# A change to a kernel

A Trainium2 kernel in raw Bass. Each change is traced through the code before it is run; then its result is given, and at the end why.

## The inputs

From the reference program:

~~~python
D_MODEL = 1024
BATCH = 1
SEQ = 128
DEPTH = 2
DEC_BATCH = 1
DEC_SEQ = 128
PAST_LEN = 128
GRID_W = 64
N_HEADS = 4
QK_NOPE = 128
QK_ROPE = 64
V_DIM = 128
Q_LORA = 384
KV_LORA = 256
POOL_W = 512
POOL_GROUPS = 4
POOL_WINDOWS = (2, 4, 8, 16)
POOL_CH = POOL_W // POOL_GROUPS
D_MIX = N_HEADS * V_DIM + POOL_W
D_IN = Q_LORA + KV_LORA + QK_ROPE + POOL_W
D_FF = 2816
N_EXPERTS = 8
TOP_K = 2
D_FF_EXPERT = 3584
N_DENSE = (DEPTH + 1) // 2
N_MOE = DEPTH // 2
ROPE_BASE = 10000.0
EPS = 1e-6
Q_BLOCK = 128
kernel_name = "hymba_mla_pool_prefix_dit_step"
_drawn_inputs = setup_inputs
def setup_inputs(seed: int = 0) -> dict:
    key = jax.random.key(seed)
    ks = iter(jax.random.split(key, 32))
    f32 = jnp.float32
    def nrm(shape, fan_in, mult=1.0):
        return jax.random.normal(next(ks), shape, f32) * (mult * fan_in ** -0.5)
    def gain(shape):
        return 1.0 + 0.02 * jax.random.normal(next(ks), shape, f32)
    return {
        "x_prompt": jax.random.normal(next(ks), (BATCH, SEQ, D_MODEL), f32),
        "x_sample": jax.random.normal(next(ks), (DEC_BATCH, DEC_SEQ, D_MODEL), f32),
        "c": jax.random.normal(next(ks), (DEC_BATCH, D_MODEL), f32),
        "cache_ckv": jax.random.normal(next(ks), (DEC_BATCH, DEPTH, PAST_LEN, KV_LORA), f32),
        "cache_kpe": jax.random.normal(next(ks), (DEC_BATCH, DEPTH, PAST_LEN, QK_ROPE), f32),
        "c_ctx": jax.random.normal(next(ks), (D_MODEL,), f32),
        "norm1_g": gain((DEPTH, D_MODEL)),
        "norm2_g": gain((DEPTH, D_MODEL)),
        "w_ada": nrm((DEPTH, D_MODEL, 6 * D_MODEL), D_MODEL, 0.5),
        "b_ada": 0.02 * jax.random.normal(next(ks), (DEPTH, 6 * D_MODEL), f32),
        "w_in": nrm((DEPTH, D_MODEL, D_IN), D_MODEL),
        "q_norm_g": gain((DEPTH, Q_LORA)),
        "kv_norm_g": gain((DEPTH, KV_LORA)),
        "w_uq": nrm((DEPTH, Q_LORA, N_HEADS * (QK_NOPE + QK_ROPE)), Q_LORA),
        "w_ukv": nrm((DEPTH, KV_LORA, N_HEADS * (QK_NOPE + V_DIM)), KV_LORA),
        "w_pool": nrm((DEPTH, POOL_GROUPS, POOL_CH, POOL_CH), POOL_CH),
        "pool_scale": gain((DEPTH, POOL_W)),
        "w_out": nrm((DEPTH, D_MIX, D_MODEL), D_MIX),
        "ffn_w_gate": nrm((N_DENSE, D_MODEL, D_FF), D_MODEL),
        "ffn_w_up": nrm((N_DENSE, D_MODEL, D_FF), D_MODEL),
        "ffn_w_down": nrm((N_DENSE, D_FF, D_MODEL), D_FF),
        "moe_w_router": nrm((N_MOE, D_MODEL, N_EXPERTS), D_MODEL),
        "moe_w_gate": nrm((N_MOE, N_EXPERTS, D_MODEL, D_FF_EXPERT), D_MODEL),
        "moe_w_up": nrm((N_MOE, N_EXPERTS, D_MODEL, D_FF_EXPERT), D_MODEL),
        "moe_w_down": nrm((N_MOE, N_EXPERTS, D_FF_EXPERT, D_MODEL), D_FF_EXPERT),
        "final_norm_g": gain((D_MODEL,)),
    }
def setup_inputs(seed=0):
    import zlib
    import numpy as np
    out = dict(_drawn_inputs(seed))
    spreads = {}
    factors = {'cache_kpe': 3.466,
     'norm1_g': 2.874,
     'norm2_g': 3.145,
     'q_norm_g': 7.433,
     'kv_norm_g': 2.89,
     'pool_scale': 5.742,
     'final_norm_g': 2.796}
    for name, (base, spread) in spreads.items():
        noise = np.random.default_rng([zlib.crc32(name.encode()), seed]).standard_normal(out[name].shape)
        drawn = base * np.exp(spread * noise) if base else spread * noise
        out[name] = __import__('jax').numpy.asarray(drawn.astype(out[name].dtype))
    for name, factor in factors.items():
        out[name] = (out[name] * factor).astype(out[name].dtype)
    return out
~~~

## The kernel

This version passes the check below. Parts that the changes do not touch are left out, as marked.

~~~python
import numpy as np
import concourse.bass as bass
from concourse import mybir
from contextlib import ExitStack
D = 1024
T = 128
DEPTH = 2
PAST = 128
GRID_W = 64
NH = 4
NOPE = 128
ROPE = 64
VD = 128
QL = 384
KL = 256
# ... lines 16 to 23 left out
KD = D // 128
KQ = QL // 128
KK = KL // 128
N2 = 2 * T
# ... lines 28 to 35 left out
PIECES = 7
CAP = 96
ROUNDS = -(-N2 // CAP)
# ... lines 39 to 55 left out
C_ID, C_ROT, C_COS, C_SIN, C_TRI, C_IOTA, C_CNT = (128 * i for i in range(7))
# ... lines 57 to 60 left out
def constants():
# ... lines 62 to 80 left out
    for g, w in enumerate(POOL_WINDOWS):
# ... lines 82 to 84 left out
DIRECT = ("cache", "uq", "ukv", "pool", "ada")
# ... lines 86 to 102 left out
def blocks_at(*place):
    return ADA_PLACES[place][0] if place in ADA_PLACES else ()
# ... lines 105 to 108 left out
def stream():
# ... lines 110 to 112 left out
    for l in range(DEPTH):
# ... lines 114 to 116 left out
        out += latents[:-2] + [("uq", l, 0), ("uq", l, 1)] + latents[-2:] + [("ukv", l, 0)]
# ... lines 118 to 129 left out
STREAM = stream()
ITEM = {x: n for n, x in enumerate(STREAM)}
N0 = len(STREAM)
MOE0 = -(-N0 // SLOTS) * SLOTS
PIECE0 = [2 * sum(x[0] not in DIRECT for x in STREAM[:n]) for n in range(N0 + 1)]
MP0 = PIECE0[N0]
def first(kind, l, j):
    return PIECE0[ITEM[kind, l, j]]
def end(kind, l, j):
    return PIECE0[ITEM[kind, l, j] + 1]
def within(kind, l, j):
    return PIECE0[min(ITEM[kind, l, j] + SLOTS + 1, N0)]
# ... lines 142 to 147 left out
for _n, _x in enumerate(STREAM):
    _count[_n % SLOTS] += 16 * TRANSFERS.get(_x[0], 1)
    ARRIVED.append(_count[_n % SLOTS])
DIRECT_USED = {("cache", 0): 1, ("uq", 0): 2, ("uq", 1): 2, ("ukv", 0): 3, ("pool", 0): 4}
# ... lines 152 to 155 left out
E_ITEM = {x: i for i, x in enumerate(EXPERT)}
# ... lines 157 to 163 left out
assert all(a // RING == (a + n - 1) // RING for a, n in zip(E_BEGIN, E_SIZE))
# ... lines 165 to 179 left out
def program(nc, ins, consts, y_prompt, y_sample, new_ckv, new_kpe):
# ... lines 181 to 186 left out
    AX = mybir.AxisListType
    SCALE = float(NOPE + ROPE) ** -0.5
    ctx = ExitStack()
    with ctx:
# ... lines 191 to 199 left out
        high = sb("high", 128, PIECES, PIECE, dt=f32r)
        low = sb("low", 128, PIECES, PIECE, dt=f32r)
# ... lines 202 to 204 left out
        xT = sb("xT", 128, KD, N2)
        sq = sb("sq", 128, KD, N2)
# ... lines 207 to 218 left out
        stat = sb("stat", 128, 64)
# ... lines 220 to 228 left out
            return int(np.prod(shape))
        def view(t, at, *shape):
            a = t[:, at:at + words(*shape)]
            if len(shape) == 1:
                return a
            names = "abcd"[:len(shape)]
            return a.rearrange(f"p ({' '.join(names)}) -> p {' '.join(names)}", **dict(zip(names, shape)))
        hx = sb("hx", 128, KD, 2, N2, dt=f32r)
        hid = sb("hid", 128, 2 * NH * 3 * 128)
        arena_at = place_at[0]
        arena = sb("arena", 128, 9216)
        assert place_at[0] <= nc.sbuf_usable_end, (place_at[0], nc.sbuf_usable_end)
        at = [0]
        def cut(*shape):
            at[0] += words(*shape)
            assert at[0] <= 9216, at[0]
            return view(arena, at[0] - words(*shape), *shape)
        xin = view(arena, 0, 2, D)
        vrow = view(arena, 2 * D, 2, 128)
        cqT = cut(KQ, N2)
        ckvT = cut(KK, T + T + PAST)
        kpe_raw = cut(N2)
# ... lines 251 to 263 stand in the diff
        poolT = sq[:, 0:NG, :]
        fsg, fh = view(hid, 0, 2, FC * 2), view(hid, 2 * FC * 2, 2, FC * 2)
        place_at[0] = arena_at
        fx = sb("fx", 128, 2, FC // 128, 2, N2, dt=f32r)
        place_at[0] = shared
        h2 = sb("h2", 128, 2, D)
        P = sb("P", 128, NE, 2, CAP)
        PT = sb("PT", 128, NE + 1, 2, 128, dt=f32r)
        PT_now = sb("PT_now", 128, 2, 128, dt=f32r)
        Yh = sb("Yh", 128, D, dt=f32r)
        Yl = sb("Yl", 128, D, dt=f32r)
        xg = sb("xg", 128, KD, CAP)
        eT = [sb(f"eT_{s}", 128, SG, E_WIDTH[s] // 32, 32) for s in range(NSTEP)]
        sg = sb("sg", 128, SG, 512)
        xt = sb("xt", 128, 2, D)
        fin = sb("fin", 128, D)
        assert place_at[0] <= nc.sbuf_usable_end, (place_at[0], nc.sbuf_usable_end)
        yout = h2
        spare = sq[:, :, :].rearrange("p k t -> p (k t)").rearrange("p (r n) -> p r n", r=4)
        gated, hm = spare[:, 0:2, :], spare[:, 2:4, :]
        squared_x = (sg[:, 0, :], sg[:, 1, :], sg[:, 2, :], hm[:, 0, :])
        Yt = cst[:, C_CNT:C_CNT + 512]
        gate = xT[:, :, :].rearrange("p k t -> p (k t)").rearrange("p (b d) -> p b d", b=2)
        ps = ctx.enter_context(nc.psum_tensor("ps", [128, 8, 512], f32))
# ... lines 288 to 303 left out
        k_ready, v_ready, s_done, nmx_ready, p_ready, pn_ready = (sem(x) for x in ("k_ready", "v_ready", "s_done", "nmx_ready", "p_ready", "pn_ready"))
        pT_done, pT_low_ready, pT_high_ready, o_done, oh_ready, ol_ready = (sem(x) for x in ("pT_done", "pT_low_ready", "pT_high_ready", "o_done", "oh_ready", "ol_ready"))
# ... lines 306 to 323 left out
        ident = cst[:, C_ID:C_ID + 128]
# ... lines 325 to 337 left out
        def raw_piece(n, half):
# ... lines 339 to 343 left out
            if kind == "in" and j == 2 and half:
                return a[:, :, 128:].rearrange("p k (o n) -> p k o n", o=1).to_broadcast([128, KD, 2, ROPE])
            return a[:, :, half * 128:(half + 1) * 128]
        def halves(q, like):
            for t in (high, low):
                a = t[:, q % PIECES, :]
# ... lines 350 to 353 left out
        def free(eng, n):
# ... lines 355 to 359 left out
            else:
                eng.wait_ge(low_ready, PIECE0[n + 1])
# ... lines 362 to 368 left out
        def _(sp):
            def by_rows(name):
                return ins[name].rearrange("l (k p) n -> l p k n", p=128)
            w = {x: by_rows(y) for x, y in (("ada", "w_ada"), ("in", "w_in"), ("uq", "w_uq"), ("ukv", "w_ukv"), ("out", "w_out"),
# ... lines 373 to 377 left out
            for n, (kind, l, j) in enumerate(STREAM):
# ... lines 379 to 389 left out
                elif kind == "uq":
                    a, b = ((0, 2), (2, KQ))[j]
                    sp.dma_start(slot(n, b - a, NH * (NOPE + ROPE)), w["uq"][l][:, a:b, :]).then_inc(s, 16)
                elif kind == "ukv":
                    sp.dma_start(slot(n, KK, NH * (NOPE + VD)), w["ukv"][l]).then_inc(s, 16)
# ... lines 395 to 403 left out
            def load(e, i):
# ... lines 405 to 407 left out
                one = slice(e, e + 1) if isinstance(e, int) else bass.ds(e, 1)
# ... lines 409 to 452 left out
            for b, to in enumerate((y_prompt, y_sample)):
# ... lines 454 to 457 left out
        def _(pool):
            step = Steps(pool, pool_step)
# ... lines 460 to 467 left out
            for l in range(DEPTH):
                pool.wait_ge(u_ready, l + 1)
                src = up
                for g, w in enumerate(POOL_WINDOWS):
# ... lines 472 to 475 left out
                    step(last)
                    cnt = cst[:, C_CNT + g * 128:C_CNT + (g + 1) * 128]
                    for b in range(2):
                        last = nc.gpsimd.tensor_tensor(poolT[:, g, b * T:(b + 1) * T], dst[:, g, b, PAD - w // 2:PAD - w // 2 + T], cnt, ALU.mult)
                    step(last)
# ... lines 481 to 484 left out
                    else:
                        step(last)
                    src = dst
        @block.scalar
        def _(act):
            step = Steps(act, act_step)
# ... lines 491 to 501 left out
            def upto(q_end):
                for q in range(split[0], min(q_end, MP0)):
                    n = next(n for n in range(N0) if PIECE0[n + 1] > q)
                    half = q - PIECE0[n]
                    if half == 0:
                        act.wait_ge(in_slot[n % SLOTS], ARRIVED[n])
                    if q >= PIECES:
                        act.wait_ge(pieces_used, q - PIECES + 1)
                    raw = raw_piece(n, half)
                    A(next(halves(q, raw)), raw, ACT.Copy).then_inc(high_ready, 1)
                    split[0] = q + 1
            AHEAD = PIECES - 1
# ... lines 514 to 527 left out
            def norm_b(t, halves_too=True):
# ... lines 529 to 536 left out
                for q in range(2 if halves_too else 0):
                    act.wait_ge((h_ready, h_last_ready)[q], t + 1)
                    A(hx[:, 4 * q:4 * q + 4, 0, :], hT[:, 4 * q:4 * q + 4, :], ACT.Copy).then_inc(hxh_ready, 1)
            def take_rows(m):
                act.wait_ge(ada_used, 2 * m + 2)
                if m >= 2:
                    act.wait_ge(modT_done, m - 1)
                A(mrow[:, m % 2, :], mod_rows_of(m), ACT.Copy).then_inc(mrow_ready, 1)
            for m in blocks_at("start", 0):
# ... lines 546 to 549 left out
                take_rows(m)
            def mixer(l):
                if l:
                    upto(min(first("in", l, 0) + AHEAD, within("down", 0, FSTEPS - 1)))
                    for m in blocks_at("start", l)[:1]:
                        squares(2 * l, range(4))
                        take_rows(m)
                    norm_a(2 * l)
                norm_b(2 * l)
                if l:
                    for m in blocks_at("start", l)[1:]:
                        take_rows(m)
                upto(end("in", l, 4))
                act.wait_ge(pieces_used, end("in", l, 2))
                A(cqT[:, 0:2, :], ps[:, 1, :], ACT.Copy)
                A(cqT[:, 2, :], ps[:, 2, 0:N2], ACT.Copy)
                A(kpe_raw, ps[:, 2, N2:2 * N2], ACT.Copy)
                step(A(rqk, ps[:, 3, :], ACT.Copy))
                A(sqqk[:, 0:KQ, :], cqT, ACT.Square)
                A(sqqk[:, KQ:, :], rqk, ACT.Square).then_inc(sqqk_ready, 1)
                upto(min(end("in", l, 4) + AHEAD, within("in", l, 4)))
                act.wait_ge(ssqk_done, l + 1)
                A(rtqk[:, 0:2], ps[:, 1, 0:2], ACT.Sqrt, scale=1.0 / QL, bias=eps[:, 0:1])
                A(rtqk[:, 2:4], ps[:, 1, 2:4], ACT.Sqrt, scale=1.0 / KL, bias=eps[:, 0:1]).then_inc(rtqk_ready, 1)
                for m in blocks_at("latents", l)[:-1]:
                    take_rows(m)
                act.wait_ge(direct_used, 4 * l + DIRECT_USED["uq", 0])
                A(qT[:, 0:2, :], ps[:, 4, :], ACT.Copy)
                A(qT[:, 2:4, :], ps[:, 5, :], ACT.Copy)
                A(qpe, ps[:, 3, :], ACT.Copy).then_inc(qraw_ready, 1)
                take_rows(blocks_at("latents", l)[-1])
                act.wait_ge(kv_done, 3 * l + 1)
                for h, b in enumerate((4, 5, 3, 1)):
# ... lines 583 to 606 stand in the diff
                A(kv_out[:, :], ps[:, 3, 0:KL + ROPE], ACT.Copy).then_inc(kv_out_ready, 1)
# ... lines 608 to 617 stand in the diff
                upto(end("gate", 0, 0) if l == 0 else MP0)
                norm_a(2 * l + 1)
                for m in gap[1:2]:
                    take_rows(m)
                if l:
                    act.wait_ge(xt_done, 1)
                    for b, half in ((0, 0), (1, 0), (0, 1)):
                        A(xt[:, b, 512 * half:512 * (half + 1)], ps[:, X_BANK[b, half], :], ACT.Copy).then_inc(xt_first_ready, 1)
                norm_b(2 * l + 1, l == 0)
                for m in gap[2:3]:
                    take_rows(m)
            mixer(0)
            for c in range(FSTEPS):
                upto(min(end("gate", 0, c) + AHEAD, within("gate", 0, c)))
                for m in blocks_at("norm", 0)[3:] if c == 0 else ():
                    take_rows(m)
                act.wait_ge(pieces_used, end("gate", 0, c))
                if c >= 2:
                    act.wait_ge(fh_ready, c - 1)
                A(fsg[:, c % 2, :], ps[:, 0, :], ACT.Silu).then_inc(fsg_ready, 1)
                for m in blocks_at("ffn", c):
                    take_rows(m)
                upto(min(end("up", 0, c) + AHEAD, within("up", 0, c)))
# ... lines 641 to 643 left out
                A(fx[:, c % 2, :, 0, :], fh[:, c % 2, :].rearrange("p (k t) -> p k t", t=N2), ACT.Copy).then_inc(fxh_ready, 1)
            mixer(1)
            act.wait_ge(gate_done, 2)
            for b, half in ((0, 0), (1, 1)):
                A(gate[:, b, 512 * half:512 * (half + 1)], ps[:, GATE_BANK[b, half], :], ACT.Copy).then_inc(gate_first_ready, 1)
            act.wait_ge(top2_ready, 1)
            A(stat[:, 26:28], stat[:, 24:26], ACT.Exp).then_inc(e1_ready, 1)
            act.wait_ge(e1_ready, 1)
            A(stat[:, 28:29], stat[:, 24:25], ACT.Silu).then_inc(esg_ready, 1)
            act.wait_ge(h2T_done, 1)
            act.dma_start(fin[:, :], ins["final_norm_g"].rearrange("(o n) -> o n", o=1).to_broadcast([128, D])).then_inc(fin_in, 16)
            A(h2[:, 0, 0:512], ps[:, 0, :], ACT.Copy)
            A(h2[:, 0, 512:1024], ps[:, 1, :], ACT.Copy)
            A(h2[:, 1, 0:512], ps[:, 2, :], ACT.Copy)
            A(h2[:, 1, 512:1024], ps[:, 3, :], ACT.Copy).then_inc(h2_ready, 1)
            def take_xg(n):
                act.wait_ge(gat_done, n)
                A(xg[:, 0:4, :], ps[:, GATHER_BANK, 0:4 * CAP].rearrange("p (k t) -> p k t", k=4), ACT.Copy).then_inc(xg_first_ready, 1)
            def take_Y(n, even=Y_even_ready, added=Y_ready, high_half=Yh_ready):
                A(Yh[0:CAP, 0:512], ps[0:CAP, 6, :], ACT.Copy).then_inc(high_half, 1)
                A(Yt[0:64, :], ps[0:64, 7, :], ACT.Copy).then_inc(even, 1)
                A(Yh[64:CAP, 512:1024], ps[96:128, 6, :], ACT.Copy).then_inc(high_half, 1)
                act.wait_ge(added, n)
                A(Yh[0:64, 512:1024], Yt[0:64, :], ACT.Copy).then_inc(high_half, 1)
            def experts(rnd):
# ... lines 669 to 672 left out
                def expert(e, begins=False, ends=False):
# ... lines 674 to 677 left out
                    for s, width in enumerate(E_WIDTH):
                        if begins:
                            act.wait_ge(PT_done, 2 * rnd + s + 1)
                            A(PT[0:CAP, 4 * s + 1:4 * s + 3, :, :], ps[0:CAP, PLACES_BANKS[0], :].rearrange("p (e b t) -> p e b t", e=2, b=2), ACT.Copy).then_inc(PT_first_ready, 1)
# ... lines 682 to 699 left out
            def square(r):
                b, half, _ = COMBINE_END[r]
                act.wait_ge(xt_end, r + 1)
                A(squared_x[r], xt[:, b, 512 * half:512 * (half + 1)], ACT.Square, accum_out=stat[:, 2 * b + half:2 * b + half + 1]).then_inc(yss_ready, 1)
# ... lines 704 to 713 left out
        def _(dve):
            step = Steps(dve, dve_step)
            V = nc.vector
            split = [0]
            AHEAD = PIECES - 1
            def upto(q_end):
                for q in range(split[0], min(q_end, MP0)):
                    n = next(n for n in range(N0) if PIECE0[n + 1] > q)
                    raw = raw_piece(n, q - PIECE0[n])
                    hi, lo = halves(q, raw)
                    dve.wait_ge(high_ready, q + 1)
                    V.tensor_tensor(lo, raw, hi, ALU.subtract).then_inc(low_ready, 1)
                    split[0] = q + 1
# ... lines 727 to 734 left out
            def norm_a(t, blocks=()):
                dve.wait_ge(rt_ready, t + 1)
                V.reciprocal(rt[:, :], rt[:, :]).then_inc(rs_ready, 1)
# ... lines 738 to 741 left out
                if t == 2 * DEPTH:
                    for k in range(KD):
                        V.scalar_tensor_tensor(hT[:, k, :], xT[:, k, :], vecT[:, V_FIN + k:V_FIN + k + 1], rs, ALU.mult, ALU.mult).then_inc(h_ready, 1)
                else:
                    for q in (1, 0):
                        x = slice(4 * q, 4 * q + 4)
                        V.tensor_tensor(hT[:, x, :], xT[:, x, :], rs.rearrange("p (o t) -> p o t", o=1).to_broadcast([128, 4, N2]), ALU.mult).then_inc(normed, 1)
                    dve.wait_ge(normed, 2 * t + 2)
            def norm_b(t, halves_too=True):
                l, i = divmod(t, 2)
                for k in range(KD // 2):
                    for b in range(2):
                        x = hT[:, k, b * T:(b + 1) * T]
                        last = V.tensor_scalar(x, x, amod[:, l, i, k, b:b + 1], mod[:, l, 24 * i + k, b:b + 1], ALU.mult, ALU.add)
                last.then_inc(h_ready, 1)
                if halves_too:
                    for q in range(2):
                        dve.wait_ge(hxh_ready, 2 * t + q + 1)
                        x = slice(4 * q, 4 * q + 4)
                        V.tensor_tensor(hx[:, x, 1, :], hT[:, x, :], hx[:, x, 0, :], ALU.subtract).then_inc(hx_ready, 1)
            def take_mod(m):
                l, j = divmod(m, ADA_ITEMS)
                dve.wait_ge(modT_done, m + 1)
                step(V.reduce_sum(msum[:, m % 2, :, :], mod_turned(m)[:, :, :, 0:2].rearrange("p q i c -> p q c i"), AX.X))
                bias = vecT[:, V_BADA + 48 * l + 4 * j:V_BADA + 48 * l + 4 * j + 4].rearrange("p (m o) -> p m o", o=1).to_broadcast([128, 4, 2])
                V.tensor_tensor(mod[:, l, 4 * j:4 * j + 4, :], msum[:, m % 2, :, :], bias, ALU.add).then_inc(mod_ready, 1)
            def take_amod(l, i):
                dve.wait_ge(mod_ready, l * ADA_ITEMS + 6 * i + 4)
                sc, vg = ((8, V_N1), (32, V_N2))[i]
                g = vecT[:, vg + KD * l:vg + KD * (l + 1)].rearrange("p (m o) -> p m o", o=1).to_broadcast([128, KD, 2])
                V.scalar_tensor_tensor(amod[:, l, i, :, :], mod[:, l, sc:sc + KD, :], 1.0, g, ALU.add, ALU.mult).then_inc(amod_ready, 1)
# ... lines 773 to 780 left out
            def residual(l, i, k, src):
                for b in range(2):
                    x = xT[:, k, b * T:(b + 1) * T]
                    last = V.scalar_tensor_tensor(x, src(k, b), mod[:, l, 24 * i + 16 + k, b:b + 1], x, ALU.mult, ALU.add)
# ... lines 785 to 788 left out
            def mixer(l):
                if l:
                    upto(min(first("in", l, 0) + AHEAD, within("down", 0, FSTEPS - 1)))
# ... lines 792 to 799 left out
                V.tensor_copy(ckvT[:, :, 2 * T:], ps[:, 3, 0:2 * PAST].rearrange("p (k t) -> p k t", k=KK))
# ... lines 801 to 804 left out
                upto(min(end("in", l, 4) + AHEAD, within("in", l, 4)))
# ... lines 806 to 813 left out
                V.reciprocal(rtqk[:, :], rtqk[:, :]).then_inc(rqk_ready, 1)
# ... lines 815 to 817 left out
                V.tensor_tensor(kpeT[:, T:2 * T], kpe_raw[:, T:2 * T], cst[:, C_COS:C_COS + T], ALU.mult)
                step(V.tensor_tensor(rope_t[:, 0, :], ps[:, 2, 0:T], cst[:, C_SIN:C_SIN + T], ALU.mult))
                V.tensor_tensor(kpeT[:, T:2 * T], kpeT[:, T:2 * T], rope_t[:, 0, :], ALU.add).then_inc(kpe_ready, 1)
                dve.wait_ge(rqk_done, l + 1)
                for m in range(KQ):
                    V.scalar_tensor_tensor(cqT[:, m, :], cqT[:, m, :], vecT[:, V_QG + KQ * l + m:V_QG + KQ * l + m + 1], ps[:, 3, 0:N2], ALU.mult, ALU.mult)
                for m in range(KK):
                    last = V.scalar_tensor_tensor(ckvT[:, m, 0:N2], rqk[:, m, :], vecT[:, V_KG + KK * l + m:V_KG + KK * l + m + 1], ps[:, 3, N2:2 * N2], ALU.mult, ALU.mult)
                last.then_inc(qkvn_ready, 1)
                for m in blocks_at("latents", l)[:-1]:
                    take_mod(m)
                dve.wait_ge(qpe_rot_done, l + 1)
                cos, sin = (cst[:, a:a + T].rearrange("p (o t) -> p o t", o=1).to_broadcast([128, 2, T]) for a in (C_COS, C_SIN))
                q2 = qpe
                V.tensor_tensor(q2[:, :, T:], q2[:, :, T:], cos, ALU.mult)
                step(V.tensor_tensor(rope_t, ps[:, 2, 0:N2].rearrange("p (j t) -> p j t", j=2), sin, ALU.mult))
                V.tensor_tensor(q2[:, :, T:], q2[:, :, T:], rope_t, ALU.add).then_inc(qpe_ready, 1)
                take_mod(blocks_at("latents", l)[-1])
                for i, b in enumerate((0, 6, 7)):
                    if i < 2:
                        dve.wait_ge(kv_done, 3 * l + 2 + i)
                    else:
                        dve.wait_ge(direct_used, 4 * l + DIRECT_USED["ukv", 0])
# ... lines 841 to 871 stand in the diff
                    upto(min(end("out", l, j) + AHEAD, within("out", l, j)))
                    if j == 2:
                        for m in blocks_at("out", l)[:-1]:
                            take_mod(m)
                    dve.wait_ge(pieces_used, end("out", l, j))
                    for m in (2 * j, 2 * j + 1):
                        residual(l, 0, m, lambda k, b: ps[:, k // 2, (k % 2) * N2 + b * T:(k % 2) * N2 + (b + 1) * T])
                for m in blocks_at("out", l)[-1:]:
                    take_mod(m)
                take_amod(l, 1)
                upto(end("gate", 0, 0) if l == 0 else MP0)
                gap = blocks_at("norm", l)
                norm_a(2 * l + 1, gap[:1])
                norm_b(2 * l + 1, l == 0)
                for m in gap[1:2]:
                    take_mod(m)
            mixer(0)
            for c in range(FSTEPS):
                if c == 0:
                    upto(end("up", 0, c))
                    for m in blocks_at("norm", 0)[2:3]:
                        take_mod(m)
                upto(min(end("up", 0, c) + AHEAD, within("up", 0, c)))
                dve.wait_ge(pieces_used, end("up", 0, c))
                dve.wait_ge(fsg_ready, c + 1)
                V.tensor_tensor(fh[:, c % 2, :], fsg[:, c % 2, :], ps[:, 1, :], ALU.mult).then_inc(fh_ready, 1)
                dve.wait_ge(fxh_ready, c + 1)
                dve.wait_ge(fh_ready, c + 1)
                V.tensor_tensor(fx[:, c % 2, :, 1, :], fh[:, c % 2, :].rearrange("p (k t) -> p k t", t=N2), fx[:, c % 2, :, 0, :], ALU.subtract).then_inc(fx_ready, 1)
                for m in blocks_at("norm", 0)[3:] if c == 0 else blocks_at("ffn", c):
                    take_mod(m)
                if c:
                    upto(min(end("down", 0, c - 1) + AHEAD, within("down", 0, c - 1)))
            upto(min(end("down", 0, FSTEPS - 1) + AHEAD, within("down", 0, FSTEPS - 1)))
            for k in range(KD):
# ... lines 907 to 910 left out
                residual(0, 1, k, lambda k, b: ps[:, 2 + k // 2, (k % 2) * N2 + b * T:(k % 2) * N2 + (b + 1) * T])
# ... lines 912 to 919 left out
            lg = stat[:, 32:48].rearrange("p (b e) -> p b e", b=2)
            step(V.tensor_copy(lg, ps[:, 4, 0:16].rearrange("p (b e) -> p b e", b=2)))
            for b in range(2):
                last = V.max(rt8[:, b, :], lg[:, b, :])
            step(last)
            for b in range(2):
                V.max_index(rti[:, b, :], rt8[:, b, :], lg[:, b, :])
            last = V.tensor_tensor(stat[:, 24:26], rt8[:, :, 1], rt8[:, :, 0], ALU.subtract)
            last.then_inc(top2_ready, 1)
            dve.wait_ge(top2_ready, 1)
            step(V.tensor_copy(stat[:, 48:52].rearrange("p (b j) -> p b j", b=2), rti[:, :, 0:2]))
            iota8 = cst[:, C_IOTA:C_IOTA + NE]
            for b in range(2):
                for j in range(2):
                    last = V.tensor_scalar(oh[:, j, b, :], iota8, stat[:, 48 + 2 * b + j:49 + 2 * b + j], None, ALU.is_equal)
            step(last)
            V.tensor_tensor(oh[:, 2, :, :], oh[:, 0, :, :], oh[:, 1, :, :], ALU.add).then_inc(sel_ready, 1)
            dve.wait_ge(e1_ready, 1)
            step(V.tensor_scalar(stat[:, 52:54], stat[:, 26:28], 1.0, None, ALU.add))
            step(V.reciprocal(stat[:, 52:54], stat[:, 52:54]))
            step(V.tensor_tensor(stat[:, 54:56], stat[:, 52:54], stat[:, 26:28], ALU.mult))
            for b in range(2):
                last = V.tensor_scalar(oh[:, 0, b, :], oh[:, 0, b, :], stat[:, 52 + b:53 + b], None, ALU.mult)
            step(last)
            for b in range(2):
                last = V.scalar_tensor_tensor(w_slot[:, b, 1:], oh[:, 1, b, :], stat[:, 54 + b:55 + b], oh[:, 0, b, :], ALU.mult, ALU.add)
            step(last)
            dve.wait_ge(rank_done, 1)
            step(V.scalar_tensor_tensor(oh[:, 0, :, :], ps[:, 5, 0:16].rearrange("p (b e) -> p b e", b=2), 1.0, oh[:, 2, :, :], ALU.add, ALU.mult))
            step(V.tensor_scalar(oh[:, 0, :, :], oh[:, 0, :, :], -1.0, None, ALU.add))
# ... lines 950 to 961 left out
            def count_over():
                step(V.reduce_max(stat[:, 56:57], ps[:, 5, 16:16 + NE], AX.X))
                step(V.tensor_scalar(stat[:, 57:58], stat[:, 56:57], OVER_LIMIT, None, ALU.is_gt))
                V.tensor_copy(over[:, :], stat[:, 57:58]).then_inc(over_ready, 1)
# ... lines 966 to 980 left out
            def weigh(e, n, r, combined=cmb_done, weighted=gated_ready, places=COMBINE):
# ... lines 982 to 984 left out
                V.scalar_tensor_tensor(gated[:, r % 2, :], ps[:, bank, :], w, gate[:, b, 512 * half:512 * (half + 1)], ALU.mult, ALU.mult).then_inc(weighted, 1)
# ... lines 986 to 994 left out
            def experts(rnd):
# ... lines 996 to 1002 left out
                def expert(e, begins=False, ends=False):
# ... lines 1004 to 1006 left out
                    for s, width in enumerate(E_WIDTH):
# ... lines 1008 to 1011 left out
                        for g in range(SG):
# ... lines 1013 to 1021 left out
                            V.tensor_tensor(hm[:, turn % 2, 0:width], sg[:, g, 0:width], ps[:, UP_BANKS[g], 0:width], ALU.mult).then_inc(eh_ready, 1)
# ... lines 1023 to 1037 left out
            def mean(b):
                dve.wait_ge(yss_ready, b + 3)
                V.tensor_scalar(rt[:, b:b + 1], stat[:, 2 * b:2 * b + 1], stat[:, 2 * b + 1:2 * b + 2], EPS * D, ALU.add, ALU.add).then_inc(yrt_ready, 1)
            def scaled(b):
                dve.wait_ge(yrt_ready, 2 * b + 2)
                V.reciprocal(rt[:, b:b + 1], rt[:, b:b + 1]).then_inc(yrs_ready, 1)
                dve.wait_ge(yrs_ready, b + 1)
                V.scalar_tensor_tensor(yout[:, b, :], xt[:, b, :], rt[:, b:b + 1], fin[:, :], ALU.mult, ALU.mult).then_inc(y_ready, 1)
# ... lines 1046 to 1054 left out
        def _(pe):
            mm = nc.tensor.matmul
            def arrived(kind, l, j):
                n = ITEM[kind, l, j]
                pe.wait_ge(in_slot[n % SLOTS], ARRIVED[n])
                return n
            def piece(q, k):
                pe.wait_ge(low_ready, q + 1)
                return tuple(t[:, q % PIECES, :].rearrange("p (k n) -> p k n", k=k) for t in (high, low))
            pe.wait_ge(small_in, 16 * 10)
            for a, r in ((0, 128), (1, V_B_ROWS)):
                last = nc.tensor.transpose(ps[:, 0, 128 * a:128 * a + r], vrow[0:r, a, :], ident[0:r, 0:r])
            last.then_inc(vecT_done, 1)
            pe.wait_ge(x_in, 32)
            for b in range(2):
                for k in range(KD):
                    last = nc.tensor.transpose(ps[:, 1 + 2 * b + k // 4, (k % 4) * 128:(k % 4 + 1) * 128], xin[:, b, k * 128:(k + 1) * 128], ident)
            last.then_inc(xT_done, 1)
            pe.wait_ge(ones_set, 1)
            def norm(t):
                if t == 0:
                    pe.wait_ge(vecT_ready, 1)
                for k in range(KD):
# ... lines 1078 to 1083 left out
                    if t == 2 * DEPTH - 1:
                        for b in range(2):
                            last = nc.tensor.transpose(ps[:, X_BANK[b, k // 4], k % 4 * 128:(k % 4 + 1) * 128], xT[:, k, b * T:(b + 1) * T], ident)
                        if k == KD - 1:
                            last.then_inc(xt_done, 1)
            def spread(t):
                pe.wait_ge(rs_ready, t + 1)
                for b in range(2):
                    last = mm(ps[:, 0, 256 + b * T:256 + (b + 1) * T], rt[:, b:b + 1].to_broadcast([128, 128]), ident, start=True, stop=True)
                last.then_inc(rs_done, 1)
            pe.wait_ge(silu_ready, 1)
            def mod_rows(m):
# ... lines 1096 to 1098 left out
                for half, (l, j) in enumerate(ada_items(m)):
# ... lines 1100 to 1104 left out
            def turn_mod(m):
# ... lines 1106 to 1109 left out
                for q in range(4):
                    last = nc.tensor.transpose(mod_turned(m)[:, q, :, :].rearrange("p i x -> p (i x)"), mrow[:, m % 2, q * 128:(q + 1) * 128], ident)
# ... lines 1112 to 1123 left out
            def project(out, q, order, waits=None):
                hi, lo = piece(q, KD)
                for n, k in enumerate(order):
# ... lines 1127 to 1132 left out
                    xh, xl = hx[:, k, 0, :], hx[:, k, 1, :]
# ... lines 1134 to 1137 left out
            def half_bank(bank, half):
                return ps[:, bank, half * N2:(half + 1) * N2]
            def direct(out, ws, x):
                for k, w in enumerate(ws):
                    last = mm(out, w, x[:, k, :], start=k == 0, stop=k == len(ws) - 1)
                return last
            def mixer(l):
# ... lines 1145 to 1157 left out
                for m in range(3):
                    last = nc.tensor.transpose(ps[:, 3, m * 128:(m + 1) * 128], cache[:, m, :], ident)
                last.then_inc(direct_used, 1)
                for i, (bank, half) in enumerate(((1, 0), (1, 1), (2, 0), (3, 0), (3, 1), (2, 1), (4, 0), (4, 1), (5, 0), (5, 1))):
# ... lines 1162 to 1167 left out
                for m in range(KQ + KK):
                    for b in range(2):
                        a = 2 * (m >= KQ) + b
                        last = mm(ps[:, 1, a:a + 1], sqqk[:, m, b * T:(b + 1) * T], ones[:, 0:1], start=m == 0 and b == 0, stop=m in (KQ - 1, KQ + KK - 1), skip_group_check=True)
# ... lines 1172 to 1178 left out
                for a in range(4):
                    last = mm(ps[:, 3, a * 128:(a + 1) * 128], rtqk[:, a:a + 1].to_broadcast([128, 128]), ident, start=True, stop=True)
# ... lines 1181 to 1185 left out
                w0 = slot(arrived("uq", l, 0), 2, NH * (NOPE + ROPE))
                w1 = slot(arrived("uq", l, 1), 1, NH * (NOPE + ROPE))
                wq = [w0[:, 0, :], w0[:, 1, :], w1[:, 0, :]]
                for h in range(NH):
                    a = h * (NOPE + ROPE)
                    direct(half_bank(4 + h // 2, h % 2), [w[:, a:a + NOPE] for w in wq], cqT)
                for h in range(NH):
                    a, pp = h * (NOPE + ROPE) + NOPE, slice(64 * (h % 2), 64 * (h % 2) + 64)
                    last = direct(ps[pp, 3, h // 2 * N2:(h // 2 + 1) * N2], [w[:, a:a + ROPE] for w in wq], cqT)
                last.then_inc(direct_used, 1)
                turn_mod(blocks_at("latents", l)[-2])
                mod_rows(blocks_at("latents", l)[-1])
                pe.wait_ge(qraw_ready, l + 1)
                pe.wait_ge(kpe_ready, l + 1)
                q2 = qpe
                mm(ps[:, 2, 0:N2], rot, q2[:, :, T:], start=True, stop=True).then_inc(qpe_rot_done, 1)
                turn_mod(blocks_at("latents", l)[-1])
                w = slot(arrived("ukv", l, 0), KK, NH * (NOPE + VD))
                for h, b in enumerate((4, 5, 3, 1)):
                    last = direct(ps[:, b, 0:3 * 128], [w[:, k, h * 256:h * 256 + NOPE] for k in range(KK)], ckvT)
                last.then_inc(kv_done, 1)
                wv = w.rearrange("p k (h n) -> p k h n", h=NH)
                pe.wait_ge(mod_ready, blocks_at("latents", l)[-1] + 1)
                for i, b in enumerate((0, 6, 7)):
                    for k in range(KK):
                        last = mm(ps[:, b, :], ckvT[:, k, i * 128:(i + 1) * 128], wv[:, k, :, NOPE:], start=k == 0, stop=k == KK - 1)
                    last.then_inc(kv_done if i < 2 else direct_used, 1)
                pe.wait_ge(k_ready, l + 1)
                pe.wait_ge(v_ready, l + 1)
                pe.wait_ge(qpe_ready, l + 1)
                for h in range(NH):
                    pp = slice(64 * (h % 2), 64 * (h % 2) + 64)
# ... lines 1218 to 1252 stand in the diff
                pe.wait_ge(pooledl_ready, l + 1)
                for m in range(KD):
                    if m == 4:
                        modulation(blocks_at("out", l))
                    if m == 6:
                        pe.wait_ge(kv_out_ready, l + 1)
                    project(half_bank(m // 2, m % 2), first("out", l, m // 2) + m % 2, OUT_ORDER)
                for m in blocks_at("out", l)[-1:]:
                    turn_mod(m)
                gap = blocks_at("norm", l)
                mod_rows(gap[0])
                norm(2 * l + 1)
                for m in gap[1:2]:
                    mod_rows(m)
                turn_mod(gap[0])
                spread(2 * l + 1)
                for m in gap[2:3]:
                    mod_rows(m)
                for m in gap[1:2]:
                    turn_mod(m)
                for m in gap[3:]:
                    mod_rows(m)
            mixer(0)
            def ffn_down(c):
                pe.wait_ge(fx_ready, c + 1)
                for k in range(FC // 128):
                    hi, lo = piece(first("down", 0, c) + k, 1)
                    xh, xl = fx[:, c % 2, k, 0, :], fx[:, c % 2, k, 1, :]
                    for m in range(KD):
                        o = half_bank(2 + m // 2, m % 2)
                        a, z = c == 0 and k == 0 and m % 2 == 0, c == FSTEPS - 1 and k == FC // 128 - 1
                        mc = slice(m * 128, (m + 1) * 128)
# ... lines 1285 to 1288 left out
            def ffn_down_last():
# ... lines 1290 to 1292 left out
                for m in range(KD):
                    o, mc = half_bank(2 + m // 2, m % 2), slice(m * 128, (m + 1) * 128)
                    for k, (hi, lo) in enumerate(parts):
# ... lines 1296 to 1303 left out
            for c in range(FSTEPS):
                for w, kind in enumerate(("gate", "up")):
# ... lines 1306 to 1322 left out
            for i, ((b, half), bank) in enumerate(GATE_BANK.items()):
                if bank == 0:
                    pe.wait_ge(normed, 2 * (2 * DEPTH - 1) + 2)
                for k in range(4 * half, 4 * half + 4):
                    row = mod[:, 1, 40 + k, b:b + 1].to_broadcast([128, 128])
                    last = mm(ps[:, bank, k % 4 * 128:(k % 4 + 1) * 128], row, ident, start=True, stop=True)
# ... lines 1329 to 1341 left out
            for b in range(2):
                for k in range(KD):
                    last = nc.tensor.transpose(ps[:, 2 * b + k // 4, (k % 4) * 128:(k % 4 + 1) * 128], hT[:, k, b * T:(b + 1) * T], ident)
# ... lines 1345 to 1360 left out
            def combine(n, turns=range(4), now=now_ready, halves_of_Y=(Yh_ready, Yl_ready), combined=cmb_done, weighted=gated_ready, places=COMBINE):
                for r in turns:
# ... lines 1363 to 1365 left out
                    if places == COMBINE:
                        if r == 2:
                            pe.wait_ge(weighted, 4 * n - 2)
                        for ready, parts in zip(halves_of_Y, (3, 2)):
                            pe.wait_ge(ready, parts * n)
                    else:
                        for ready, parts in zip(halves_of_Y, ((1, 3), (1, 2))):
                            pe.wait_ge(ready, parts[half])
                    for part, y in enumerate((Yh, Yl)):
# ... lines 1375 to 1379 left out
            def experts(rnd):
# ... lines 1381 to 1386 left out
                def turn_places(turn):
# ... lines 1388 to 1390 left out
                    for x in range(4):
                        e = 4 * turn + x
                        pe.wait_ge(P_ready, NE * rnd + e + 1)
                        for b in range(2):
                            c = (2 * (e % 2) + b) * 128
                            last = nc.tensor.transpose(ps[0:CAP, PLACES_BANKS[x // 2], c:c + 128], P[:, e, b, :], ident)
                    last.then_inc(PT_done, 1)
                def expert(e, begins=False, ends=False):
# ... lines 1399 to 1402 left out
                    def gate_up(s, kk):
# ... lines 1404 to 1406 left out
                        for g in range(SG):
# ... lines 1408 to 1411 left out
                            for t, bank in enumerate((GATE_BANKS[g], UP_BANKS[g])):
# ... lines 1413 to 1419 left out
                    def down(s, i):
# ... lines 1421 to 1423 left out
                        for n, (odd, g, half, bank, group) in enumerate(DOWN):
# ... lines 1425 to 1469 left out
def kernel(**inputs):
# ... lines 1471 to 1481 left out
    outs = [nc.dram_tensor(f"out_{i}", s, f32, kind="ExternalOutput").ap() for i, s in enumerate(_OUTS)]
# ... lines 1483 to 1485 left out
~~~

## The check

Each version is built for the chip and then run in the instruction-level simulator with its race detector on. The run must end, and the outputs must be finite and agree with the reference within bounds. A version can fail by a data race, a semaphore race, a deadlock, NaN or inf, wrong values, a read of memory that it has not written, or a refusal by the build. The simulator fills memory that was never written with NaN and refuses most reads of bytes that still belong to an earlier tile.

## Change 1, to the kernel above

~~~diff
--- before.py
+++ after.py
@@ -251,13 +251,12 @@
         kpeT = cut(T + T + PAST)
         sqqk = cut(KQ + KK, N2)
         rqk = cut(2, N2)
+        p = view(arena, at[0] - (KQ + KK + 2) * N2, NH, 3 * 128)
         qT = cut(NH, N2)
         qpe = cut(2, N2)
-        qq = arena[:, at[0] - (NH + 2) * N2:at[0]]
         rope_t = cut(2, T)
         kT = view(hid, 0, NH, 3 * 128)
         v = view(hid, NH * 3 * 128, 3, NH * VD)
-        p = qq.rearrange("p (h t) -> p h t", h=NH)
         pT = kT
         up = cut(NG, 2, TP)
         win = cut(2, NG * 2 * TP)
@@ -583,24 +582,26 @@
                     last = A(kT[:, h, :], ps[:, b, 0:3 * 128], ACT.Copy)
                 last.then_inc(k_ready, 1)
                 upto(min(PIECE0[ITEM["ukv", l, 0]] + PIECES, within("ukv", l, 0)))
-                act.wait_ge(nmx_ready, l + 1)
                 for h in range(NH):
+                    if h % 2 == 0:
+                        act.wait_ge(nmx_ready, 2 * l + h // 2 + 1)
                     for b, (a, z) in enumerate(((0, T), (T, 3 * T))):
                         last = A(p[:, h, a:z], ps[:, 4 + h, a:z], ACT.Exp, bias=stat[:, 8 + 2 * h + b:9 + 2 * h + b],
                                  scale=SCALE, accum_out=stat[:, 16 + 2 * h + b:17 + 2 * h + b])
-                last.then_inc(p_ready, 1)
+                    if h % 2:
+                        last.then_inc(p_ready, 1)
                 for m in blocks_at("softmax", l):
                     take_rows(m)
-                act.wait_ge(pT_done, l + 1)
-                A(pT[:, 0, :], ps[:, 1, 0:3 * 128], ACT.Copy)
-                A(pT[:, 1, :], ps[:, 2, 0:3 * 128], ACT.Copy).then_inc(pT_low_ready, 1)
+                act.wait_ge(pT_done, 2 * l + 1)
+                A(pT[:, 0, :], ps[:, 2, 0:3 * 128], ACT.Copy)
+                A(pT[:, 1, :], ps[:, 3, 0:3 * 128], ACT.Copy).then_inc(pT_low_ready, 1)
                 act.wait_ge(direct_used, 4 * l + DIRECT_USED["pool", 0])
                 for g in range(NG):
                     last = A(hx[:, NH + g, 0, :], ps[:, 6 + g // 2, (g % 2) * N2:(g % 2 + 1) * N2], ACT.Copy, scale=vecT[:, V_PS + NG * l + g:V_PS + NG * l + g + 1])
                 last.then_inc(pooledh_ready, 1)
-                act.wait_ge(o_done, l + 1)
-                A(hx[:, 0:2, 0, :], ps[:, 4, :].rearrange("p (h t) -> p h t", h=2), ACT.Copy)
-                A(hx[:, 2:4, 0, :], ps[:, 5, :].rearrange("p (h t) -> p h t", h=2), ACT.Copy).then_inc(oh_ready, 1)
+                for i in range(2):
+                    act.wait_ge(o_done, 2 * l + i + 1)
+                    A(hx[:, 2 * i:2 * i + 2, 0, :], ps[:, 4 + i, :].rearrange("p (h t) -> p h t", h=2), ACT.Copy).then_inc(oh_ready, 1)
                 act.wait_ge(kv_outT_done, l + 1)
                 if l:
                     act.wait_ge(stored, 32)
@@ -608,10 +609,11 @@
                 act.wait_ge(kv_out_ready, l + 1)
                 act.dma_start(new_ckv[0, l], kv_out[:, 0:KL]).then_inc(stored, 16)
                 act.dma_start(new_kpe[0, l], kv_out[:, KL:KL + ROPE]).then_inc(stored, 16)
-                for m in blocks_at("out", l):
-                    take_rows(m)
                 for j in range(4):
                     upto(min(end("out", l, j) + AHEAD, within("out", l, j)))
+                    if j == 0:
+                        for m in blocks_at("out", l):
+                            take_rows(m)
                     squares(2 * l + 1, (j,))
                 gap = blocks_at("norm", l)
                 take_rows(gap[0])
@@ -841,31 +843,35 @@
                     last = V.tensor_copy(v[:, i, :], ps[:, b, :])
                 last.then_inc(v_ready, 1)
                 upto(min(PIECE0[ITEM["ukv", l, 0]] + 4, within("ukv", l, 0)))
-                dve.wait_ge(s_done, l + 1)
                 mx = stat[:, 0:8].rearrange("p (h b) -> p h b", b=2)
-                V.reduce_max(mx[:, :, 0], ps[:, 4:8, 0:T], AX.X)
-                step(V.reduce_max(mx[:, :, 1], ps[:, 4:8, T:3 * T], AX.X))
-                V.tensor_scalar(stat[:, 8:16], stat[:, 0:8], -SCALE, None, ALU.mult).then_inc(nmx_ready, 1)
-                dve.wait_ge(p_ready, l + 1)
-                step(V.reciprocal(stat[:, 16:24], stat[:, 16:24]))
                 ri = stat[:, 16:24].rearrange("p (h b) -> p h b", b=2)
-                V.tensor_tensor(p[:, :, 0:T], p[:, :, 0:T], ri[:, :, 0:1].to_broadcast([128, NH, T]), ALU.mult)
-                V.tensor_tensor(p[:, :, T:], p[:, :, T:], ri[:, :, 1:2].to_broadcast([128, NH, 2 * T]), ALU.mult).then_inc(pn_ready, 1)
+                for i in range(2):
+                    hs = slice(2 * i, 2 * i + 2)
+                    dve.wait_ge(s_done, 2 * l + i + 1)
+                    V.reduce_max(mx[:, hs, 0], ps[:, 4 + 2 * i:6 + 2 * i, 0:T], AX.X)
+                    step(V.reduce_max(mx[:, hs, 1], ps[:, 4 + 2 * i:6 + 2 * i, T:3 * T], AX.X))
+                    V.tensor_scalar(stat[:, 8 + 4 * i:12 + 4 * i], stat[:, 4 * i:4 * i + 4], -SCALE, None, ALU.mult).then_inc(nmx_ready, 1)
+                for i in range(2):
+                    hs = slice(2 * i, 2 * i + 2)
+                    dve.wait_ge(p_ready, 2 * l + i + 1)
+                    step(V.reciprocal(stat[:, 16 + 4 * i:20 + 4 * i], stat[:, 16 + 4 * i:20 + 4 * i]))
+                    V.tensor_tensor(p[:, hs, 0:T], p[:, hs, 0:T], ri[:, hs, 0:1].to_broadcast([128, 2, T]), ALU.mult)
+                    V.tensor_tensor(p[:, hs, T:], p[:, hs, T:], ri[:, hs, 1:2].to_broadcast([128, 2, 2 * T]), ALU.mult).then_inc(pn_ready, 1)
                 for m in blocks_at("softmax", l)[:1]:
                     take_mod(m)
-                upto(min(PIECE0[ITEM["ukv", l, 0]] + PIECES, within("ukv", l, 0)))
-                dve.wait_ge(pT_done, l + 1)
-                V.tensor_copy(pT[:, 2, :], ps[:, 3, 0:3 * 128])
+                dve.wait_ge(pT_done, 2 * l + 2)
+                V.tensor_copy(pT[:, 2, :], ps[:, 1, 0:3 * 128])
                 V.tensor_copy(pT[:, 3, :], ps[:, 0, 0:3 * 128]).then_inc(pT_high_ready, 1)
                 for m in blocks_at("softmax", l)[1:]:
                     take_mod(m)
+                upto(min(PIECE0[ITEM["ukv", l, 0]] + PIECES, within("ukv", l, 0)))
                 dve.wait_ge(pooledh_ready, l + 1)
                 for g in range(NG):
                     last = V.scalar_tensor_tensor(hx[:, NH + g, 1, :], ps[:, 6 + g // 2, (g % 2) * N2:(g % 2 + 1) * N2],
                                                   vecT[:, V_PS + NG * l + g:V_PS + NG * l + g + 1], hx[:, NH + g, 0, :], ALU.mult, ALU.subtract)
                 last.then_inc(pooledl_ready, 1)
-                dve.wait_ge(oh_ready, l + 1)
                 for i in range(2):
+                    dve.wait_ge(oh_ready, 2 * l + i + 1)
                     last = V.tensor_tensor(hx[:, 2 * i:2 * i + 2, 1, :], ps[:, 4 + i, :].rearrange("p (h t) -> p h t", h=2), hx[:, 2 * i:2 * i + 2, 0, :], ALU.subtract)
                 last.then_inc(ol_ready, 1)
                 for j in range(4):
@@ -1218,35 +1224,41 @@
                     for b, (a, z) in enumerate(((0, T), (T, 3 * T))):
                         mm(ps[:, 4 + h, a:z], qT[:, h, b * T:(b + 1) * T], kT[:, h, a:z], start=True, stop=False)
                         last = mm(ps[:, 4 + h, a:z], q2[pp, h // 2, b * T:(b + 1) * T], kpeT[pp, a:z], start=False, stop=True)
-                last.then_inc(s_done, 1)
+                    if h % 2:
+                        last.then_inc(s_done, 1)
                 beside = blocks_at("softmax", l)
                 for m in beside:
                     mod_rows(m)
-                pe.wait_ge(p_ready, l + 1)
+                def turn_p(heads, banks):
+                    for h, b in zip(heads, banks):
+                        for i in range(3):
+                            last = nc.tensor.transpose(ps[:, b, i * 128:(i + 1) * 128], p[:, h, i * 128:(i + 1) * 128], ident)
+                    last.then_inc(pT_done, 1)
+                pe.wait_ge(pn_ready, 2 * l + 1)
+                turn_p((0, 1), (2, 3))
+                pe.wait_ge(p_ready, 2 * l + 2)
                 pe.wait_ge(pool_ready, l + 1)
                 wp = slot(arrived("pool", l, 0), NG, 128)
                 for g in range(NG):
                     last = mm(half_bank(6 + g // 2, g % 2), wp[:, g, :], poolT[:, g, :], start=True, stop=True)
                 last.then_inc(direct_used, 1)
                 turn_mod(beside[0])
-                pe.wait_ge(pn_ready, l + 1)
+                pe.wait_ge(pn_ready, 2 * l + 2)
                 pe.wait_ge(mrow_ready, beside[-1] + 1)
-                for h, b in enumerate((1, 2, 3, 0)):
-                    for i in range(3):
-                        last = nc.tensor.transpose(ps[:, b, i * 128:(i + 1) * 128], p[:, h, i * 128:(i + 1) * 128], ident)
-                last.then_inc(pT_done, 1)
+                turn_p((2, 3), (1, 0))
                 for m in beside[1:]:
                     turn_mod(m)
-                pe.wait_ge(pT_low_ready, l + 1)
-                pe.wait_ge(pT_high_ready, l + 1)
                 pe.wait_ge(mod_ready, beside[-1] + 1)
                 for h in range(NH):
+                    if h % 2 == 0:
+                        pe.wait_ge((pT_low_ready, pT_high_ready)[h // 2], l + 1)
                     o = half_bank(4 + h // 2, h % 2)
                     vh = slice(h * VD, (h + 1) * VD)
                     mm(o[:, 0:T], v[:, 0, vh], pT[:, h, 0:128], start=True, stop=True)
                     mm(o[:, T:], v[:, 1, vh], pT[:, h, 128:256], start=True, stop=False)
                     last = mm(o[:, T:], v[:, 2, vh], pT[:, h, 256:384], start=False, stop=True)
-                last.then_inc(o_done, 1)
+                    if h % 2:
+                        last.then_inc(o_done, 1)
                 for m in range(KK):
                     nc.tensor.transpose(ps[:, 3, m * 128:(m + 1) * 128], ckvT[:, m, 0:T], ident)
                 nc.tensor.transpose(ps[:, 3, KL:KL + ROPE], kpe_raw[0:ROPE, 0:T], ident[0:ROPE, 0:ROPE]).then_inc(kv_outT_done, 1)
~~~

### Trace

1. The hunks, in order.
   - Buffers: `p` moves from the `qT`+`qpe` words (`qq`) to `view(arena, at[0] - (KQ + KK + 2) * N2, NH, 3 * 128)`, just after `rqk`. `qq` disappears.
   - Scalar: Exp waits `nmx_ready` per head pair and increments `p_ready` per pair. The first `pT` copies wait `pT_done` at 2l+1 and read banks 2 and 3. `o_done`/`oh_ready` go per pair. `take_rows` of the "out" blocks moves behind the first `upto`.
   - Vector: max, negation, reciprocal and scaling go per pair. `pT` heads 2 and 3 come from banks 1 and 0. One `upto` moves later.
   - Tensor: `s_done`, `pT_done` and `o_done` increment twice a layer. `turn_p` uses banks (2,3) then (1,0). The `pT` waits are split inside the head loop.

2. Size and place of `p`. N2 = 256, so sqqk is 5·256 = 1280 words and rqk is 512, together 1792. `p` needs 4·384 = 1536 and starts at the first word of sqqk, covering it and `rqk[:, 0, :]`. The cut pointer does not move, so no space changes. The move is needed: with pairs, Exp writes `p` heads 0 and 1 while the scores of heads 2 and 3 still read `qT` and `qpe`, and the new place is disjoint from both.

3. Does anything still read sqqk or rqk when Exp writes? The sqqk matmuls end before `ssqk_done`, which the Scalar queue waits for (`act.wait_ge(ssqk_done, l + 1)`). The last printed rqk reader is the Vector op into `ckvT[:, m, 0:N2]`, before `qkvn_ready`. Exp waits `nmx_ready`, raised later by that Vector queue. In the other direction, layer 1 rewrites sqqk after `pieces_used >= end("in", 1, 2)`; the Tensor engine reaches that after all of layer 0's transposes of `p`. `kpe_raw` and `ckvT`, used by the output transposes, lie before sqqk and are untouched.

4. Score banks. Heads 0..3 go to banks 4..7.
   - `if h % 2: last.then_inc(s_done, 1)` gives l=0 values 1 (banks 4,5) and 2 (6,7), and l=1 values 3 and 4. Vector waits 2l+i+1: 1, 2, 3, 4.
   - While Vector reduces banks 4,5 the Tensor engine writes 6,7. While Vector reduces 6,7, Scalar reads 4,5 in Exp. Exp of head 2 waits `nmx_ready` 2l+2, which follows the reduce of 6,7.
   The PSUM page makes a collision depend on bank and quadrant; these pairs never share a bank.

5. Columns of `stat`. For i=0, maxima use 0:4, negated 8:12, sums 16:20; for i=1, 4:8, 12:16, 20:24. Head h, half b uses 8+2h+b and 16+2h+b, so heads 2 and 3 are 12..15 and 20..23, matching. Vector's reciprocal on 16:20 runs beside Scalar's accumulations into 20:24, which are different bytes. The second `reduce_max` has `step`, and Vector's queue is FIFO, so the negation sees both; the reciprocal has `step` before its result is used, as the DRAIN warning of the Vector page demands. Operand shapes agree: `mx[:, hs, 0]` is [128, 2] from [128, 2, T], and `ri[:, hs, 0:1]` broadcasts to [128, 2, T].

6. Is `p` scaled before it is transposed? `pn_ready` rises on the second multiply of each pair, after `p_ready` of that pair. `turn_p((0, 1), (2, 3))` waits 2l+1 and `turn_p((2, 3), (1, 0))` waits 2l+2. Each pair is normalised first.

7. Are banks 2 and 3 free at the first `turn_p`? Bank 2 held the q rotation, read by Vector before `qpe_ready`; bank 3 held K of head 2, read before `k_ready`. Both were waited for ahead of the scores. The remaining question is the softmax row blocks: `mod_rows(m)` for `beside` is issued just before, and the `mrow_ready` wait now stands only before banks 1 and 0. If those rows sat in bank 2 or 3, the first transposes would overwrite them. The bank of `mod_rows_of` is in lines left out. The printed text shows only that rows cannot be in 4..7 then, and that the wait still guards 1 and 0. Open, without evidence of a fault.

8. Other bank traffic. Pool products enter 6,7 after `pe.wait_ge(p_ready, 2 * l + 2)`, so all Exp reads are over; `turn_mod(beside[0])` follows the same wait. Scalar copies 2,3 while the Tensor engine writes 1,0. `kv_outT` writes bank 3 after `pT_low_ready`. Output products write 0 and 1 after `pT_high_ready`, waited at h=2.

9. `pT` aliases `kT`. Scalar writes `pT[:, 0]` after `pT_done` 2l+1. All four heads' score matmuls are issued before that transpose, and the TensorE page says matmuls complete in program order, so kT is dead. The products of heads 0 and 1 read only what `pT_low_ready` covers, and 2 and 3 wait `pT_high_ready`: index h // 2 = 0, 0, 1, 1.

10. Attention output. Bank 4 is complete at `o_done` 2l+1, bank 5 at 2l+2. Scalar copies bank 4 while the Tensor engine writes 5. Vector subtracts bank 4 after `oh_ready` 2l+1 while Scalar may read 5. `mod_ready` of `beside[-1]` is still waited before banks 4,5 are rewritten. `ol_ready` rises once, after both. Its consumer in `project` is in lines left out.

11. Can the pair waits cycle? Scalar: Exp pair 0, `nmx_ready` 2, Exp pair 1, softmax rows, `pT_done` 1. Tensor: both `s_done`, row blocks, `pn_ready` 1, transposes, `p_ready` 2, pool, `turn_mod`, `pn_ready` 2, `mrow_ready`, transposes. Vector: `s_done` 1 and 2, `p_ready` 1 and 2, `take_mod`, `pT_done` 2. Each awaited increment lies earlier in another queue than anything that depends on it.

12. The moved `upto` on Vector. It produces at most pieces +4..+6 after "ukv", as far as `within("ukv", l, 0)` allows, now after `pT_done` 2l+2. A cycle would need the pool item or a softmax block to wait for a slot freed only by those pieces. Pieces 4..6 belong to the third and fourth "out" items, assuming four "out" items follow, and a slot frees an item SLOTS later in the stream; the pool item and the softmax blocks are used before "out". The exact stream order is left out, but nothing printed makes a cycle.

13. The moved `take_rows` on Scalar. At j=0, `upto` reaches end("out",0)+6, eight pieces past the base; the eighth waits `pieces_used` base+1, the first "out" piece, which needs `ol_ready` work already done. `within("out", l, 0)` limits it to items whose slots need only items up to out 0 freed. The Tensor engine reaches `modulation` at m == 4 with pieces 0..3, already split, so `take_rows` is met. Vector's `take_mod` of the last "out" block comes later, after its j loop.

14. Weighing. No printed line shows a race, a deadlock or a shape fault. The riskiest new access is the transpose into banks 2 and 3 before `mrow_ready`; `qpe_ready` and `k_ready` close their known readers, and the rows' bank remains unseen. Next come the left-out stream order and any hidden user of the doubled semaphores. The forecast is that the version will pass.

Verdict before the run: it passes the check (chance of passing: 82 in 100).

### Result

The version passed the check. It also gave the right result on a Trainium2 chip.

## Why change 1 passed

A near version failed with a data race:

~~~text
RaceCondition: Single-core race (core 0)
WRITE(arena_76) without proper synchronization with prior op READ(arena_76) which is PE instruction #426, but this WRITE is only synchronized with PE instructions through #425.
Prior Instruction I-4457 :  PE Matmult out=[dt.float32@ps_set+3072:[[4096, 128], [1, 128]]] in=[dt.float32@hid_75_set+768:[[3072, 128], [1, 128]], dt.float32@arena_76_set+4480:[[9216, 128], [1, 128]]] start_tensor_calc=True stop_tensor_calc=False tile_size=(128, 128) tile_position=(0, 0) 
[cut]
~~~

From that version to this one:

~~~diff
--- before.py
+++ after.py
@@ -252,11 +252,10 @@
         sqqk = cut(KQ + KK, N2)
         rqk = cut(2, N2)
+        p = view(arena, at[0] - (KQ + KK + 2) * N2, NH, 3 * 128)
         qT = cut(NH, N2)
         qpe = cut(2, N2)
-        qq = arena[:, at[0] - (NH + 2) * N2:at[0]]
         rope_t = cut(2, T)
         kT = view(hid, 0, NH, 3 * 128)
         v = view(hid, NH * 3 * 128, 3, NH * VD)
-        p = qq.rearrange("p (h t) -> p h t", h=NH)
         pT = kT
         up = cut(NG, 2, TP)
~~~

The easiest break is Exp of the first pair, which now starts after `act.wait_ge(nmx_ready, 2 * l + h // 2 + 1)`. At h=0 that orders it only behind the first `s_done`, so the Tensor engine may still be scoring heads 2 and 3 from `qT`. The line that keeps this right is `p = view(arena, at[0] - (KQ + KK + 2) * N2, NH, 3 * 128)`.

By the cuts, `qT` is at arena words 3968 to 4992 and `qpe` runs to 5504. The new `p` is 2176 to 3712, over `sqqk` and `rqk[:, 0, :]`. The printed readers of both end before the `nmx_ready` increment.

The near version kept `p` on `qq`, 3968 to 5504. Its message names a matmul into `ps` + 3072, which is bank 6, reading `hid` + 768 and arena + 4480: the first product of head 2. The WRITE is not named; it is likely the second Exp of head 1, words 4480 to 4736.

The rule comes from the message and the code: a write must be ordered behind every earlier read of those bytes. In the first kernel, `act.wait_ge(nmx_ready, l + 1)` stood behind the one `s_done` for all four heads, so `qq` was safe there.

The trace in hindsight. Step 2 decided it: it put `p` clear of `qT` and `qpe` and called the move needed because heads 2 and 3 still read them. The near version's message shows that hazard, with head 2's read. Step 3 added that the new place is free. 

Steps 7, 10, 12 and 13 rested partly on left-out lines: the bank of `mod_rows_of`, the consumer of `ol_ready`, the stream order and the slot limits. The pass leaves no fault from these in the simulator; the bank itself stays unprinted. The chip gave the right result separately.

To carry over. When one wait over all heads is split into waits per pair, check each buffer laid over the inputs of the pairs that have not yet run, because the old single wait may have been all that ordered its first write.
